# A change to a kernel

A Trainium2 kernel in raw Bass for eight cores. Each change is traced through the code before it is run; then its result is given, and at the end why.

## The inputs

From the reference program:

~~~python
D_MODEL = 1024
BATCH = 4
SEQ = 4096
DEPTH = 1
N_META = 16
CONV_WIDTH = D_MODEL
CONV_KERNEL = 31
POOL_WIDTH = D_MODEL
POOL_WINDOWS = (2, 4, 8, 16)
N_POOL_GROUPS = len(POOL_WINDOWS)
POOL_GROUP_DIM = POOL_WIDTH // N_POOL_GROUPS
N_BRANCHES = 2
D_FF = int(math.ceil(8 * D_MODEL / 3 / 256) * 256)
D_IN = 2 * CONV_WIDTH + POOL_WIDTH + N_BRANCHES * D_MODEL
RMS_EPS = 1e-6
LN_EPS = 1e-5
kernel_name = "hybrid_conv_pool_gated_encoder_block"
def setup_inputs(seed: int = 0) -> dict:
    key = jax.random.key(seed)
    ks = jax.random.split(key, 24)
    f32 = jnp.float32
    L, D = DEPTH, D_MODEL
    def nrm(k, shape, fan_in):
        return jax.random.normal(k, shape, f32) * (fan_in ** -0.5)
    def gain(k, shape):
        return 1.0 + 0.05 * jax.random.normal(k, shape, f32)
    return {
        "x": jax.random.normal(ks[0], (BATCH, SEQ, D), f32),
        "meta_tokens": jax.random.normal(ks[1], (N_META, D), f32),
        "g_mix": gain(ks[2], (L, D)),
        "w_in": nrm(ks[3], (L, D, D_IN), D),
        "b_gate": 0.02 * jax.random.normal(ks[4], (L, N_BRANCHES * D), f32),
        "w_dw": nrm(ks[5], (L, CONV_KERNEL, CONV_WIDTH), CONV_KERNEL),
        "b_dw": 0.02 * jax.random.normal(ks[6], (L, CONV_WIDTH), f32),
        "ln_g": gain(ks[7], (L, CONV_WIDTH)),
        "ln_b": 0.02 * jax.random.normal(ks[8], (L, CONV_WIDTH), f32),
        "w_conv_out": nrm(ks[9], (L, CONV_WIDTH, D), CONV_WIDTH),
        "w_pool": nrm(ks[10], (L, N_POOL_GROUPS, POOL_GROUP_DIM, POOL_GROUP_DIM), POOL_GROUP_DIM),
        "pool_scale": gain(ks[11], (L, POOL_WIDTH)),
        "w_pool_out": nrm(ks[12], (L, POOL_WIDTH, D), POOL_WIDTH),
        "w_o": nrm(ks[13], (L, D, D), D),
        "g_ffn": gain(ks[14], (L, D)),
        "w_ffn_gate": nrm(ks[15], (L, D, D_FF), D),
        "w_ffn_up": nrm(ks[16], (L, D, D_FF), D),
        "w_ffn_down": nrm(ks[17], (L, D_FF, D), D_FF),
        "g_final": gain(ks[18], (D,)),
    }
~~~

## The kernel

This version passes the check below.

~~~python
import collections
import numpy as np
import concourse.bass as bass
import concourse.mybir as mybir
from concourse.bass_utils import run_bass_kernel_spmd
F32 = mybir.dt.float32
BF16 = mybir.dt.bfloat16
ALU = mybir.AluOpType
AF = mybir.ActivationFunctionType
D = 1024
KC = 8
SEQ = 4096
BATCH = 4
NMETA = 16
DFF = 2816
NFC = DFF // 128
NCORES = 8
TOK = 2048
TT = 512
NB = TOK // TT
HALO = 16
PH = 4
NPC = 5
PW = 416
EXT = NPC * PW
HE = EXT // PH
HP = PW // PH
NG = 16
KW = 31
WINS = (2, 4, 8, 16)
RMS_EPS = 1e-6
LN_EPS = 1e-5
NSLOT = 9
PIECES = ((0, 256), (256, 256), (512, 256), (768, 416), (1184, 448), (1632, 448))
START = """q00 q01 q03 q02 a00 a01 a02 a03 S0 q11 n00 q10 n01 a10 q12 q13 a11 a12 t00 a13 t02 S1 t01 q23 n10 t03
q21 q22 n11 t04 q20 t12 a21 a20 t15 t05 a22 a23 t10 S2 q33 q30 q31 t11 q32 n20 t13 n21 a30 t14 t16 t06 t21 t22 t23
t26 a31 a32 t07 a33 S3 q43 t24 q42 q40 n30 n31 q41 a40 a41 q53 t25 q51 t17 t27 t20 t30 a42 t31 t32 a43 q52 t33 S4
a51 q50 n40 n41 a50 t34 t35 t36 t37 a52 a53 t40 t41 t42 S5 t43 t44 n51 n50 w0 t45 t46 t47 t50 t51 t52 t53 t54 t55
t56 t57"""
NX = len(PIECES)
RW = TT + 5
HALVES = ((0, 1024), (1024, 1024))
S_W = 1040
GRAN = 32
QSTRIDE = 1 << 22
PSUM_BASE = 1 << 21
(PC_BGA, PC_BGB, PC_PSC, PC_GMIX, PC_GFFN, PC_GFIN) = range(0, 48, 8)
PC_BDW, PC_LNG, PC_LNB = 48, 80, 112
PC_COLS = 144
class Prod:
    def __init__(self, sem):
        self.sem = sem
        self.count = 0
class Rec(Prod):
    def __init__(self, name, sem, is_pe=False):
        super().__init__(sem)
        self.name = name
        self.is_pe = is_pe
        self.ops = []
        self.waited = {}
class Sched:
    def __init__(self):
        self.bases = {}
        self.lw = {}
        self.rd = {}
        self.gcache = {}
    def gran(self, ap):
        name = ap.tensor.name
        if name not in self.bases:
            return ()
        key = (name, ap.offset, tuple(ap.ap), str(ap.dtype))
        g = self.gcache.get(key)
        if g is not None:
            return g
        base, row = self.bases[name]
        esz = mybir.dt.size(ap.dtype)
        prow, pcnt = [int(v) for v in list(ap.ap)[0]]
        p0 = (int(ap.offset) * esz) // row
        off = (int(ap.offset) * esz) % row
        pstep = max(1, prow * esz // row)
        quads = range(p0 // 32, (p0 + (pcnt - 1) * pstep) // 32 + 1)
        dims = [(int(s), int(c)) for (s, c) in list(ap.ap)[1:]] or [(1, 1)]
        ls, lc = dims[-1]
        span = ((lc - 1) * abs(ls) + 1) * esz
        offs = [off]
        for (s, c) in dims[:-1]:
            if s == 0 or c == 1:
                continue
            offs = [o + i * s * esz for o in offs for i in range(c)]
        gs = set()
        for o in offs:
            lo = (base + o) // GRAN
            hi = (base + o + span - 1) // GRAN + 1
            for q in quads:
                gs.update(range(lo + q * QSTRIDE, hi + q * QSTRIDE))
        g = frozenset(gs)
        self.gcache[key] = g
        return g
    def _deps(self, rg, wg, prod, val):
        deps = {}
        def upd(p, v):
            if deps.get(p, 0) < v:
                deps[p] = v
        lw, rd = self.lw, self.rd
        for g in rg:
            w = lw.get(g)
            if w is not None:
                upd(*w)
        for g in wg:
            w = lw.get(g)
            if w is not None:
                upd(*w)
            r = rd.get(g)
            if r:
                for p, v in r.items():
                    upd(p, v)
        for g in rg:
            r = rd.get(g)
            if r is None:
                rd[g] = {prod: val}
            else:
                r[prod] = val
        for g in wg:
            lw[g] = (prod, val)
            rd[g] = None
        return deps
    def _waits(self, rec, deps):
        for p, v in deps.items():
            if p is rec:
                if rec.is_pe:
                    continue
                assert v <= rec.count, "self-dependency on unsignaled op"
            if rec.waited.get(p, 0) >= v:
                continue
            rec.waited[p] = v
            rec.ops.append(("wait", p.sem, v))
    def _sets(self, reads, writes, xr, xw):
        rg = set(xr)
        for a in reads:
            rg.update(self.gran(a))
        wg = set(xw)
        for a in writes:
            wg.update(self.gran(a))
        return rg, wg
    def op(self, rec, fn, reads, writes, signal=True):
        rg, wg = self._sets(reads, writes, (), ())
        deps = self._deps(rg, wg, rec, rec.count + 1)
        self._waits(rec, deps)
        rec.ops.append(("ins", fn, signal))
        if signal:
            rec.count += 1
    def dma(self, rec, dsem, out_ap, in_ap, xr=(), xw=(), val=None):
        rg, wg = self._sets([in_ap], [out_ap], xr, xw)
        if val is None:
            val = dsem.count + 16
        deps = self._deps(rg, wg, dsem, val)
        if deps.get(dsem) == val:
            del deps[dsem]
        self._waits(rec, deps)
        rec.ops.append(("dma", out_ap, in_ap, dsem.sem))
        dsem.count += 16
    def wait_prod(self, rec, prod, val=None):
        val = prod.count if val is None else val
        if val > 0 and rec.waited.get(prod, 0) < val:
            rec.waited[prod] = val
            rec.ops.append(("wait", prod.sem, val))
def replay(e, rec):
    for o in rec.ops:
        if o[0] == "wait":
            e.wait_ge(o[1], o[2])
        elif o[0] == "ins":
            r = o[1](e)
            if o[2]:
                r.then_inc(rec.sem, 1)
        else:
            e.dma_start(out=o[1], in_=o[2]).then_inc(o[3], 16)
def build_nc():
    nc = bass.Bass("TRN2", target_bir_lowering=False)
    S = Sched()
    def din(name, shape, dt=F32):
        return nc.dram_tensor(name, list(shape), dt, kind="ExternalInput")
    xp_d = din("xp", [128, KC * EXT])
    xr_d = din("xr", [NB, 128, KC * TT])
    w_in = din("w_in", [40, 128, 1024])
    w_co = din("w_conv_out", [8, 128, 1024])
    w_pl = din("w_pool", [4, 128, 512])
    w_po = din("w_pool_out", [8, 128, 1024])
    w_o = din("w_o", [8, 128, 1024])
    w_fg = din("w_ffn_gate", [NFC, 128, 1024])
    w_fu = din("w_ffn_up", [NFC, 128, 1024])
    w_fd = din("w_ffn_down", [8, 128, NFC * 128])
    pc_d = din("pc", [128, PC_COLS])
    ic_d = din("invc", [128, 32])
    cw_d = din("cw", [NG, 128, 768])
    pm_d = din("pmask", [128, 128])
    out_d = nc.dram_tensor("out", [NB, 128, KC * TT], F32, kind="ExternalOutput")
    h1_d = nc.dram_tensor("h1d", [NB, 128, KC * TT], F32, kind="Internal")
    a_d = nc.dram_tensor("ad", [KC, 128, PH, HE], BF16, kind="Internal")
    base0 = (nc.sbuf_base + 63) // 64 * 64
    top = nc.sbuf_top
    cur = [base0]
    uid = [0]
    def at(name, shape, dt, off):
        uid[0] += 1
        t = nc.alloc_sbuf_tensor_at(f"{name}", list(shape), dt, offset=off)
        row = int(np.prod(shape[1:])) * mybir.dt.size(dt)
        assert off + row <= top, (name, off + row, top)
        S.bases[t.name] = (off, row)
        return t
    def reserve(nbytes):
        off = cur[0]
        cur[0] += (nbytes + 63) // 64 * 64
        assert cur[0] <= top, (cur[0], top)
        return off
    def alloc(name, shape, dt):
        return at(name, shape, dt, reserve(int(np.prod(shape[1:])) * mybir.dt.size(dt)))
    pc = alloc("pc_s", [128, PC_COLS], F32)
    ones = alloc("ones_s", [128, 128], F32)
    invc = alloc("invc_s", [128, 32], F32)
    eps = alloc("eps_s", [128, 2], F32)
    tmp8 = alloc("tmp8", [128, 8], F32)
    hb = alloc("hb", [128, 16], F32)
    oA = reserve(KC * EXT * 2)
    oB = reserve(KC * EXT * 4)
    oM = reserve(KC * TOK * 2)
    oW = reserve(16896)
    oS = reserve(NSLOT * 2048)
    NZT = 21
    oZ = reserve(NZT * 2048)
    uT = at("uT", [128, KC, PH, HE], BF16, oA)
    psb = [at(f"psb{c}", [128, EXT], F32, oB + c * EXT * 4) for c in range(KC)]
    sqx = at("sqx", [128, KC, EXT], F32, oB)
    mT = at("mT", [128, KC, PH, TT], BF16, oM)
    slot = [at(f"wslot{i}", [128, 1024], BF16, oS + i * 2048) for i in range(NSLOT)]
    slotf = [at(f"wslotf{i}", [128, 512], F32, oS + i * 2048) for i in range(NSLOT)]
    dcell = [at(f"d{c}", [128, 2, 4, 256], F32, oB + c * EXT * 4) for c in range(KC)]
    cell = [at(f"cell{c}", [128, 2, 4, 2, 256], BF16, oB + c * EXT * 4) for c in range(KC)]
    actT = [[cell[c][:, b // 2, 2 * (b % 2):2 * (b % 2) + 2, 1, :] for b in range(NB)] for c in range(KC)]
    mrg = [[cell[c][:, b // 2, 2 * (b % 2):2 * (b % 2) + 2, 0, :] for b in range(NB)] for c in range(KC)]
    def dpair(g):
        return dcell[g // 2][:, :, 2 * (g % 2):2 * (g % 2) + 2, :].rearrange("p h g x -> p h (g x)")
    def dpart(g, h):
        return dcell[g // 2][:, h, 2 * (g % 2):2 * (g % 2) + 2, :]
    acc_s = at("acc_s", [128, 2, 2, 256], F32, oW)
    acc_q = at("acc_q", [128, 2, 2, 256], F32, oW + 4096)
    cw = [at(f"cw{i}", [128, 2, 3, 4, 32], BF16, oW + 12288 + i * 1536) for i in range(3)]
    weff = at("weff", [128, KC, 1024], BF16, oW)
    xoffs = [oM, oM + 256 * 32, oM + 512 * 32, oZ, oZ + 416 * 32, oW]
    xb = [at(f"xb{i}", [128, KC, n], F32, o) for i, ((_, n), o) in enumerate(zip(PIECES, xoffs))]
    z = oZ
    RB = 16 * HE
    rep = [at(f"rep{i}", [128, 8, HE], BF16, o) for i, o in
           enumerate((z, z + RB, oB + 6 * EXT * 4, oB + 7 * EXT * 4, z + 24064, z + 32384))]
    z += 2 * RB
    dsq = [at("dsq0", [128, 2, 2, 256], F32, z), at("dsq1", [128, 2, 2, 256], F32, oW + 8192)]
    z += 4096
    sg = [at(f"sg{i}", [128, PW], F32, z + i * PW * 4) for i in range(2)]
    z += 2 * PW * 4
    aT = [at(f"aT{i}", [128, PH, HE], BF16, z + i * EXT * 2) for i in range(2)]
    z += 2 * EXT * 2
    s1 = at("s1", [128, S_W], F32, z)
    s2 = at("s2", [128, S_W], F32, z + S_W * 4)
    z += 2 * S_W * 4
    cw.append(at("cw3", [128, 2, 3, 4, 32], BF16, z))
    z += 1536
    pmask = at("pmask_s", [128, 128], F32, z)
    z += 512
    assert z <= oZ + NZT * 2048, (z - oZ, NZT * 2048)
    zt = [at(f"zt{i}", [128, TT], F32, oZ + i * 2048) for i in range(NZT)]
    h1b = [at("h1b0", [128, KC, TT], F32, oM), at("h1b1", [128, KC, TT], F32, oM + 16384),
           at("h1b2", [128, KC, TT], F32, oZ + 16384), at("h1b3", [128, KC, TT], F32, oW)]
    sq1 = [at(f"sq1_{i}", [128, TT], F32, oZ + i * 2048) for i in range(3)]
    ac1 = [at(f"ac1_{i}", [128, TT], F32, oZ + 6144 + i * 2048) for i in range(2)]
    sgf = [at(f"sgf{i}", [128, TT], F32, oZ + 10240 + i * 2048) for i in range(3)]
    vT = at("vT", [128, KC, TOK], BF16, oA)
    foff = [oM + i * 4096 for i in range(8)] + [oW + i * 4096 for i in range(4)] + \
           [oB + i * 4096 for i in range(10)]
    fT = [at(f"fT{j}", [128, TOK], BF16, foff[j]) for j in range(NFC)]
    FDB = NFC * 128 * 2
    fdoff = [oB + 40960 + i * FDB for i in range(4)] + [oZ + 16384 + i * FDB for i in range(4)]
    assert fdoff[3] + FDB <= oM and fdoff[7] + FDB <= oZ + NZT * 2048 + 2048
    wfd = [at(f"wfd{c}", [128, NFC, 128], BF16, fdoff[c]) for c in range(KC)]
    h2b = [at("h2b0", [128, KC, TT], F32, oA), at("h2b1", [128, KC, TT], F32, oA + 16384),
           at("h2b2", [128, KC, TT], F32, oS)]
    psum = []
    for i in range(8):
        t = nc.alloc_psum_tensor(f"ps{i}", [128, 512], F32)
        S.bases[t.name] = (PSUM_BASE * GRAN + i * 2048, 2048)
        psum.append(t)
    ring = [0]
    def nb():
        b = ring[0]
        ring[0] = (b + 1) % 6
        return psum[b]
    def sem(name):
        return nc.alloc_semaphore(name)
    PE = Rec("pe", sem("s_pe"), is_pe=True)
    ACT = Rec("act", sem("s_act"))
    DVE = Rec("dve", sem("s_dve"))
    POOL = Rec("pool", sem("s_pool"))
    SP = Rec("sp", sem("s_sp"))
    def dsem(name):
        return Prod(sem(name))
    cst = dsem("d_const")
    pcs = dsem("d_pc")
    cw_sem = [dsem(f"d_cw{i}") for i in range(4)]
    pms = dsem("d_pmask")
    slot_sem = [dsem(f"d_slot{i}") for i in range(NSLOT)]
    x_sem = [dsem(f"d_x{i}") for i in range(NX)]
    rep_sem = [dsem(f"d_rep{i}") for i in range(6)]
    ad_sem = [dsem(f"d_ad{i}") for i in range(4)]
    rg_sem = [dsem(f"d_rg{i}") for i in range(2 * KC)]
    h1_sem = [dsem(f"d_h1{i}") for i in range(NB)]
    sp_sem = [dsem(f"d_sp{i}") for i in range(NB)]
    fd_sem = [dsem(f"d_fd{i}") for i in range(KC)]
    h2_sem = [dsem(f"d_h2{i}") for i in range(3)]
    out_sem = dsem("d_out")
    def mm(out, lhsT, rhs, start, stop, signal=None):
        S.op(PE, lambda e: e.matmul(out, lhsT=lhsT, rhs=rhs, start=start, stop=stop),
             [lhsT, rhs], [out], signal=stop if signal is None else signal)
    def act(out, in_, func, bias=None, scale=1.0):
        kw = {}
        reads = [in_]
        if bias is not None:
            kw["bias"] = bias
            reads.append(bias)
        if not isinstance(scale, float):
            reads.append(scale)
        S.op(ACT, lambda e: e.activation(out=out, in_=in_, func=func, scale=scale, **kw), reads, [out])
    def tt(eng, out, a, b, op):
        S.op(eng, lambda e: e.tensor_tensor(out=out, in0=a, in1=b, op=op), [a, b], [out])
    def ts(eng, out, a, s, op):
        S.op(eng, lambda e: e.tensor_scalar(out=out, in0=a, scalar1=s, scalar2=None, op0=op),
             [a] + ([] if isinstance(s, float) else [s]), [out])
    def cp(eng, out, a):
        S.op(eng, lambda e: e.tensor_copy(out=out, in_=a), [a], [out])
    def ts2(eng, out, a, s, s2_, op0, op1):
        S.op(eng, lambda e: e.tensor_scalar(out=out, in0=a, scalar1=s, scalar2=s2_, op0=op0, op1=op1), [a, s], [out])
    def stt(eng, out, a, s, b, op0, op1):
        S.op(eng, lambda e: e.scalar_tensor_tensor(out=out, in0=a, scalar=s, in1=b, op0=op0, op1=op1),
             [a, b] + ([] if isinstance(s, float) else [s]), [out])
    def pcc(col, c):
        return pc[:, col + c:col + c + 1]
    wl = []
    for c in range(KC):
        wl.append((f"pool{c}", w_in.ap()[16 + c], False))
    for c in range(KC):
        wl.append((f"val{c}", w_in.ap()[c], False))
        wl.append((f"gate{c}", w_in.ap()[8 + c], False))
    def wl_gate(n, c):
        wl.append((f"g{n}{c}", w_in.ap()[(24 if n == "A" else 32) + c], False))
    def wl_po(n):
        wl.append((f"po{n}", w_po.ap()[n], False))
    wl_gate("A", 0)
    wl_gate("A", 1)
    wl_gate("B", 0)
    for g in range(4):
        wl.append((f"wpl{g}", w_pl.ap()[g], True))
    wl_po(0)
    wl_po(1)
    wl_gate("B", 1)
    for n in range(2, KC):
        wl_po(n)
    def wl_co(c):
        wl.append((f"co{c}", w_co.ap()[c], False))
    wl_gate("A", 2)
    wl_co(0)
    wl_gate("B", 2)
    wl_co(1)
    for c in range(3, KC):
        wl_gate("A", c)
        wl_gate("B", c)
        wl_co(c - 1)
    wl_co(7)
    for c in range(KC):
        wl.append((f"wo{c}", w_o.ap()[c], False))
    for j in range(NFC):
        wl.append((f"fg{j}", w_fg.ap()[j], False))
        wl.append((f"fu{j}", w_fu.ap()[j], False))
    free = collections.deque(range(NSLOT))
    wnext = [0]
    whome = {}
    def load_one():
        name, src, raw = wl[wnext[0]]
        wnext[0] += 1
        s = free.popleft()
        whome[name] = s
        dst = slotf[s][:] if raw else slot[s][:]
        S.dma(POOL, slot_sem[s], dst, src)
    def prefetch():
        while free and wnext[0] < len(wl):
            load_one()
    def w(name, k=None, n0=None, n1=None):
        s = whome[name]
        if k is None:
            return slot[s][:, n0:n1]
        return slot[s][:, k * 128:(k + 1) * 128]
    def release(*names):
        for n in names:
            free.append(whome.pop(n))
        prefetch()
    bg = collections.deque()
    def pump(n):
        for _ in range(n):
            if bg:
                bg.popleft()()
    def pump_until(done, key):
        while key not in done:
            bg.popleft()()
    def x_load(p):
        o, n = PIECES[p]
        S.dma(SP if p == 0 else POOL, x_sem[p], xb[p][:].rearrange("p k t -> p (k t)"), xp_d.ap()[:, KC * o:KC * (o + n)])
    x_load(0)
    S.dma(SP, pcs, pc[:], pc_d.ap())
    S.dma(SP, cst, invc[:], ic_d.ap())
    for p in range(NX):
        if p:
            x_load(p)
        if p < 4:
            load_one()
            load_one()
    prefetch()
    S.op(DVE, lambda e: e.memset(ones[:], 1.0 / D), [], [ones[:]])
    S.op(DVE, lambda e: e.memset(eps[:, 0:1], RMS_EPS), [], [eps[:, 0:1]])
    S.op(DVE, lambda e: e.memset(eps[:, 1:2], LN_EPS), [], [eps[:, 1:2]])
    e_rms, e_ln = eps[:, 0:1], eps[:, 1:2]
    act(tmp8[:, 0:1], e_rms, AF.Ln, bias=e_rms)
    def par(ap):
        return ap.rearrange("p (e x) -> p e x", e=PH)
    def alt(ap):
        return ap.rearrange("p (x e) -> p e x", e=PH)
    def two(ap):
        return ap.rearrange("p (f x) -> p f x", f=2)
    def square(p, h):
        o, n = PIECES[p]
        dst, x = sqx[:, 2 * h:2 * h + 2, o:o + n], xb[p][:, 2 * h:2 * h + 2, :]
        if p == 0 and h >= 2:
            tt(DVE, dst, x, x, ALU.mult)
        else:
            act(dst, x, AF.Square)
    def add_squares(p, i):
        o, n = PIECES[p]
        a_, b_, w_ = ((0, 2, 2), (4, 6, 2), (0, 4, 2), (0, 1, 1))[i]
        dst = sqx[:, a_:a_ + w_, o:o + n]
        tt(DVE, dst, dst, sqx[:, b_:b_ + w_, o:o + n], ALU.add)
    def s1_stat(p):
        o, n = PIECES[p]
        st = psum[6][:, 0:n]
        mm(st, ones[:], sqx[:, 0, o:o + n], True, True)
        act(st, st, AF.Ln, bias=e_rms)
        act(psum[7][:, 0:n], st, AF.Exp, scale=-0.5)
    def s1_norm(p, h):
        o, n = PIECES[p]
        for k in range(4 * h, 4 * h + 4):
            stt(DVE, uT[:, k, :, o // PH:(o + n) // PH], par(xb[p][:, k, :]), pcc(PC_GMIX, k), par(psum[7][:, 0:n]),
                ALU.mult, ALU.mult)
    def pool_tile(p, c):
        o, n = PIECES[p]
        b = nb()
        for k in range(KC):
            mm(par(b[:, 0:n]), w(f"pool{c}", k), uT[:, k, :, o // PH:(o + n) // PH], k == 0, k == KC - 1)
        act(alt(psb[c][:, o:o + n]), par(b[:, 0:n]), AF.Copy)
        if p == NX - 1:
            release(f"pool{c}")
    win_done = set()
    def windows(c, ti):
        g = c // 2
        wd = WINS[g]
        out = []
        t0, n = HALVES[ti]
        lo = t0 + HALO - wd // 2
        width = n + wd - 1
        step, tgl = 1, 0
        src = psb[c][:, lo:lo + width]
        m = mT[:, c, :, t0 // PH:(t0 + n) // PH]
        own = alt(psb[c][:, HALO + t0:HALO + t0 + n])
        if wd == 2:
            out.append(lambda: (tt(DVE, m, alt(src[:, 0:n]), own, ALU.subtract),
                                win_done.add(c) if ti else None))
            return out
        while step < wd:
            nw = width - step
            dst = (s1, s2)[tgl][:, 0:nw]
            out.append(lambda dst=dst, a=src[:, 0:nw], b=src[:, step:step + nw]:
                       tt(DVE, dst, a, b, ALU.add))
            src, width = dst, nw
            step *= 2
            tgl ^= 1
        assert width == n
        def fin(src=src):
            stt(DVE, m, alt(src), 1.0 / wd, own, ALU.mult, ALU.subtract)
            if ti:
                tt(DVE, tmp8[:], src[:, n - 8:n], invc[:, g * 8:(g + 1) * 8], ALU.mult)
                tt(DVE, mT[:, c, :, TOK // PH - 8 // PH:TOK // PH], alt(tmp8[:]),
                   alt(psb[c][:, HALO + TOK - 8:HALO + TOK]), ALU.subtract)
                win_done.add(c)
        out.append(fin)
        return out
    for t in START.split():
        k, p, i = t[0], int(t[1]), int(t[2:] or 0)
        if k == "q":
            square(p, i)
        elif k == "a":
            add_squares(p, i)
        elif k == "S":
            s1_stat(p)
        elif k == "n":
            s1_norm(p, i)
        elif k == "t":
            pool_tile(p, i)
            pump(1)
        else:
            for c in (6, 7):
                bg.extend(windows(c, 0))
    S.dma(SP, pms, pmask[:], pm_d.ap())
    ts(DVE, hb[:], pc[:, PC_BGA:PC_BGA + 16], 0.5, ALU.mult)
    for c in (6, 7):
        bg.extend(windows(c, 1))
    for c in range(6):
        for h in range(2):
            bg.extend(windows(c, h))
    def load_cw(g):
        S.dma(POOL, cw_sem[g % 4], cw[g % 4][:].rearrange("p i q j m -> p (i q j m)"), cw_d.ap()[g])
    def vg(c):
        for p in range(NPC):
            sl = slice(p * HP, (p + 1) * HP)
            bv, bg_ = nb(), nb()
            for k in range(KC):
                mm(par(bg_[:, 0:PW]), w(f"gate{c}", k), uT[:, k, :, sl], k == 0, k == KC - 1)
            for k in range(KC):
                mm(par(bv[:, 0:PW]), w(f"val{c}", k), uT[:, k, :, sl], k == 0, k == KC - 1)
            s_ = sg[p % 2][:]
            act(s_, bg_[:, 0:PW], AF.Sigmoid)
            tt(DVE, aT[c % 2][:, :, sl], par(bv[:, 0:PW]), par(s_), ALU.mult)
            if p == 2:
                a_out(c, 0, 3 * HP)
            pump(1)
        a_out(c, 3 * HP, HE)
        release(f"gate{c}", f"val{c}")
    def a_out(c, lo, hi):
        h = 0 if lo == 0 else 1
        S.dma(POOL, ad_sem[2 * (c % 2) + h], a_d.ap()[c][:, :, lo:hi], aT[c % 2][:, :, lo:hi], xw=[("ad", c, h)])
    def rix(g):
        return g % 2 + (4 if g // 2 == KC - 1 else 2 * (g // 2 % 2))
    def im2col(c):
        if c == 1:
            pump_until(win_done, 6)
            pump_until(win_done, 7)
        for h in range(2):
            S.wait_prod(SP, ad_sem[2 * (c % 2) + h], 16 * (c // 2 + 1))
        for i in range(2):
            r_i = rix(2 * c + i)
            tot = rep_sem[r_i].count + 16 * 8
            for j in range(8):
                src = bass.AP(a_d, (128 * c + 64 * i + 8 * j) * EXT, [[1, 4], [HE, 32], [1, RW]])
                S.dma(SP, rep_sem[r_i], rep[r_i][:, j, 0:RW], src, val=tot)
    def hgx(t):
        return t[:].rearrange("p h g x -> p h (g x)")
    def flat(t):
        return t[:].rearrange("p h g x -> p (h g x)")
    def conv(c):
        pump_until(win_done, c)
        for g in (2 * c, 2 * c + 1):
            for i in range(2):
                ps = nb()
                for q, x0 in enumerate((0, 4, 5)):
                    for j in range(4):
                        o = ps[32 * j:32 * j + 32, :]
                        lt = cw[g % 4][:, i, q, j, :]
                        r_ = rep[rix(g)][:, 4 * i + j, x0:x0 + TT]
                        S.op(PE, lambda e, o=o, lt=lt, r_=r_, q=q, j=j: e.matmul(
                            o, lhsT=lt, rhs=r_, start=(q == 0), stop=(q == 2), tile_position=(0, 32 * j)),
                            [lt, r_], [o], signal=(q == 2 and j == 3))
                bd = pcc(PC_BDW, 2 * g + i)
                act(dcell[g // 2][:, :, 2 * (g % 2) + i, :], two(ps[:]), AF.Identity, bias=bd)
                act((acc_q if g == 0 else dsq[g % 2])[:, :, i, :], two(ps[:]), AF.Square, bias=bd)
            if g == 1:
                tt(DVE, hgx(acc_s), dpair(0), dpair(1), ALU.add)
            elif g > 1:
                tt(DVE, hgx(acc_s), hgx(acc_s), dpair(g), ALU.add)
            if g > 0:
                tt(DVE, flat(acc_q), flat(acc_q), flat(dsq[g % 2]), ALU.add)
            pump(2)
            if g + 4 < NG:
                load_cw(g + 4)
    vg(0)
    im2col(0)
    for g in range(4):
        load_cw(g)
    vg(1)
    im2col(1)
    for c in range(2, KC):
        vg(c)
        conv(c - 2)
        if c == KC - 1:
            pump(len(bg))
        im2col(c)
    zfree = collections.deque(range(NZT))
    def ztile():
        return zfree.popleft()
    def tile_mm(wname, rhs, weff_c=None):
        b = nb()
        for k in range(KC):
            lhsT = w(wname, k) if weff_c is None else weff[:, k, weff_c * 128:(weff_c + 1) * 128]
            mm(two(b[:]), lhsT, rhs(k), k == 0, k == KC - 1)
        return b
    def u_rhs(b):
        x0 = HALO // PH + 256 * (b // 2)
        return lambda k: uT[:, k, 2 * (b % 2):2 * (b % 2) + 2, x0:x0 + 256]
    sA = {}
    t2 = {}
    def A(c, b):
        ps = tile_mm(f"gA{c}", u_rhs(b))
        i = sA[c, b] = ztile()
        act(zt[i][:], ps[:], AF.Tanh, bias=hb[:, c:c + 1], scale=0.5)
    def Bm(c, b):
        ps = tile_mm(f"gB{c}", u_rhs(b))
        i = t2[c, b] = ztile()
        act(zt[i][:], ps[:], AF.Tanh, bias=hb[:, KC + c:KC + c + 1], scale=0.5)
    def P(c, b):
        ps = tile_mm(None, lambda k: mT[:, k, 2 * (b % 2):2 * (b % 2) + 2, 256 * (b // 2):256 * (b // 2) + 256],
                     weff_c=c)
        i = t2[c, b]
        stt(DVE, zt[i][:], zt[i][:], 1.0, ps[:], ALU.add, ALU.mult)
    def C(c, b):
        ps = tile_mm(f"co{c}", lambda k: actT[k][b])
        i, j = sA.pop((c, b)), t2.pop((c, b))
        stt(DVE, zt[i][:], zt[i][:], 1.0, ps[:], ALU.add, ALU.mult)
        tt(DVE, mrg[c][b], two(zt[i][:]), two(zt[j][:]), ALU.add)
        zfree.append(i)
        zfree.append(j)
    zfree = collections.deque(range(NZT))
    conv(6)
    for c in range(2):
        for b in range(NB):
            A(c, b)
            pump(2)
        release(f"gA{c}")
    conv(7)
    pump(len(bg))
    ln_ids = []
    def ln_stat():
        pm, pq = psum[6], psum[7]
        for acc, ps in ((acc_s, pm), (acc_q, pq)):
            tt(DVE, acc[:, :, 0, :], acc[:, :, 0, :], acc[:, :, 1, :], ALU.add)
            mm(two(ps[:]), pmask[:], acc[:, :, 0, :], True, True)
        ln_ids.append(ztile())
        ln_ids.append(ztile())
        var, mean = zt[ln_ids[0]][:], zt[ln_ids[1]][:]
        act(mean, pm[:], AF.Copy)
        act(var, pm[:], AF.Square)
        tt(DVE, var, pq[:], var, ALU.subtract)
    def ln_rstd():
        var = zt[ln_ids[0]][:]
        act(var, var, AF.Ln, bias=e_ln)
        act(psum[7][:], var, AF.Exp, scale=-0.5)
        zfree.append(ln_ids[0])
    def half2(t, h):
        ap = t[:, 256 * h:256 * h + 256]
        return bass.AP(ap.tensor, ap.offset, [list(ap.ap)[0], [0, 2], [1, 256]])
    def silu(h, c):
        for q in range(4):
            G = 4 * c + q
            act(cell[c][:, h, q, 0, :], dcell[c][:, h, q, :], AF.Silu, bias=pcc(PC_LNB, G), scale=pcc(PC_LNG, G))
        for q in range(4):
            S.dma(SP, rg_sem[h * KC + c], cell[c][32 * q:32 * q + 32, h, :, 1, :], cell[c][:, h, q, 0, :], val=64)
    def ln_steps(h):
        far = [g for g in range(NG) if (g % 3 if h else g % 2)]
        sent = [0]
        def send(n):
            mean = half2(zt[ln_ids[1]], h)
            while sent[0] < min(n, len(far)):
                d = dpart(far[sent[0]], h)
                tt(POOL, d, d, mean, ALU.subtract)
                sent[0] += 1
        def step(g):
            send(sum(f <= g + 4 for f in far))
            d = dpart(g, h)
            if g not in far:
                tt(DVE, d, d, half2(psum[6], h), ALU.subtract)
            tt(DVE, d, d, half2(psum[7], h), ALU.mult)
            if h and g == NG - 1:
                zfree.append(ln_ids[1])
            if g >= 4 and g % 2 == 0:
                silu(h, g // 2 - 2)
        return [lambda g=g: step(g) for g in range(NG)] + [lambda: silu(h, KC - 2), lambda: silu(h, KC - 1)]
    def wps(g, km):
        return slot[whome[f"wpl{g}"]][:, km * 512:km * 512 + 256]
    def wps_scale(g):
        for km in range(2):
            src = slotf[whome[f"wpl{g}"]][:, km * 256:(km + 1) * 256]
            if WINS[g] == 2:
                ts2(POOL, wps(g, km), src, pcc(PC_PSC, 2 * g + km), 0.5, ALU.mult, ALU.mult)
            else:
                ts(POOL, wps(g, km), src, pcc(PC_PSC, 2 * g + km), ALU.mult)
    def fold(g):
        for ki in range(2):
            for h in range(2):
                ps = nb()
                for km in range(2):
                    mm(ps[:], wps(g, km)[:, ki * 128:(ki + 1) * 128],
                       w(f"po{2 * g + km}", None, h * 512, (h + 1) * 512), km == 0, km == 1)
                dst = weff[:, 2 * g + ki, h * 512:(h + 1) * 512]
                if h:
                    cp(DVE, dst, ps[:])
                else:
                    act(dst, ps[:], AF.Copy)
        release(f"wpl{g}", f"po{2 * g}", f"po{2 * g + 1}")
    for g in range(4):
        wps_scale(g)
    Bm(0, 0)
    Bm(0, 1)
    Bm(0, 2)
    ln_stat()
    Bm(0, 3)
    release("gB0")
    ln_rstd()
    bg.extend(ln_steps(0))
    bg.extend(ln_steps(1))
    def B1(b):
        Bm(1, b)
        pump(2)
    fold(0)
    pump(2)
    B1(0)
    B1(1)
    fold(1)
    pump(2)
    B1(2)
    fold(2)
    pump(2)
    B1(3)
    release("gB1")
    fold(3)
    pump(2)
    for c in range(2):
        for b in range(NB):
            P(c, b)
            pump(1)
    for b in range(NB):
        A(2, b)
        pump(2)
    def BP(c, b):
        while not zfree:
            pump(1)
        Bm(c, b)
        P(c, b)
        pump(1)
    C(0, 0)
    BP(2, 0)
    C(0, 1)
    BP(2, 1)
    C(1, 0)
    pump(2)
    C(1, 1)
    BP(2, 2)
    BP(2, 3)
    release("gA2", "gB2")
    pump(len(bg))
    C(0, 2)
    C(0, 3)
    release("co0")
    C(1, 2)
    C(1, 3)
    release("co1")
    for c in range(3, KC):
        for b in range(NB):
            A(c, b)
            Bm(c, b)
            P(c, b)
            C(c - 1, b)
        release(f"gA{c}", f"gB{c}", f"co{c - 1}")
    def x_res(eng, b):
        S.dma(eng, h1_sem[b], h1b[b][:].rearrange("p k t -> p (k t)"), xr_d.ap()[b])
    x_res(POOL, 0)
    for b in range(NB):
        C(7, b)
    release("co7")
    S.wait_prod(SP, slot_sem[whome["wo7"]])
    for b in (1, 2, 3):
        x_res(SP, b)
    def sumsq(src, n, c, eng, w_=TT):
        a = ac1[n % 2][:, 0:w_]
        if c == 0:
            act(a, src, AF.Square)
        else:
            q = sq1[c % 3][:, 0:w_]
            act(q, src, AF.Square)
            tt(eng, a, a, q, ALU.add)
    def rms_stat(n, w_=TT, last=None):
        mm(psum[6][:, 0:w_], ones[:], ac1[n % 2][:, 0:w_], True, last is None)
        if last is not None:
            mm(psum[6][:, 0:w_], ones[:], last, False, True)
        t = sq1[0][:, 0:w_]
        act(t, psum[6][:, 0:w_], AF.Ln, bias=e_rms)
        act(psum[7][:, 0:w_], t, AF.Exp, scale=-0.5)
    def v_norm(b, c):
        h = h1b[b]
        stt(DVE, vT[:, c, b * TT:(b + 1) * TT], h[:, c, :], pcc(PC_GFFN, c), psum[7][:], ALU.mult, ALU.mult)
        if c < KC - 1:
            return
        S.dma(SP, sp_sem[b], h1_d.ap()[b], h[:].rearrange("p k t -> p (k t)"))
    for b in range(NB):
        for c in range(KC):
            ps = nb()
            for k in range(KC):
                mm(two(ps[:]), w(f"wo{c}", k), mrg[k][b], k == 0, k == KC - 1)
            h = h1b[b][:, c, :]
            stt(DVE, h, ps[:], 0.5, h, ALU.mult, ALU.add)
            sumsq(h, b, c, POOL)
            if b == NB - 1:
                release(f"wo{c}")
            if b > 1:
                v_norm(b - 2, c)
            if c == KC - 1 and b > 0:
                rms_stat(b - 1)
    def gu(j, b):
        tok = slice(b * TT, (b + 1) * TT)
        pg, pu = nb(), nb()
        for k in range(KC):
            mm(pg[:], w(f"fg{j}", k), vT[:, k, tok], k == 0, k == KC - 1)
        for k in range(KC):
            mm(pu[:], w(f"fu{j}", k), vT[:, k, tok], k == 0, k == KC - 1)
        s_ = sgf[(j * NB + b) % 3][:]
        act(s_, pg[:], AF.Silu)
        tt(DVE, fT[j][:, tok], pu[:], s_, ALU.mult)
    for c in range(KC):
        v_norm(2, c)
    for j in range(2):
        for b in range(2):
            gu(j, b)
    rms_stat(3)
    for c in range(KC):
        v_norm(3, c)
    gu(0, 2)
    gu(1, 2)
    gu(0, 3)
    release("fg0", "fu0")
    gu(1, 3)
    release("fg1", "fu1")
    for j in range(2, NFC):
        for b in range(NB):
            gu(j, b)
        release(f"fg{j}", f"fu{j}")
        if j < 2 + KC:
            c = j - 2
            S.dma(POOL, fd_sem[c], wfd[c][:].rearrange("p j m -> p (j m)"), w_fd.ap()[c])
    def h2_load(b):
        q = b % 3
        S.wait_prod(SP, sp_sem[b])
        S.dma(SP, h2_sem[q], h2b[q][:].rearrange("p k t -> p (k t)"), h1_d.ap()[b])
    for b in range(3):
        h2_load(b)
    def out_norm(b, o, w_):
        h = h2b[b % 3]
        for c in range(KC):
            x = h[:, c, o:o + w_]
            stt(DVE, x, x, pcc(PC_GFIN, c), psum[7][:, 0:w_], ALU.mult, ALU.mult)
            if w_ < TT and c % 2:
                S.dma(SP, out_sem, out_d.ap()[b].rearrange("p (k t) -> p k t", k=KC)[:, c - 1:c + 1, o:o + w_],
                      h[:, c - 1:c + 1, o:o + w_])
        if w_ == TT:
            S.dma(SP, out_sem, out_d.ap()[b], h[:].rearrange("p k t -> p (k t)"))
    parts = [(0, 0, TT), (1, 0, TT), (2, 0, TT), (3, 0, 256), (3, 256, 256)]
    for n, (b, o, w_) in enumerate(parts):
        for c in range(KC):
            ps = nb()
            for j in range(NFC):
                mm(ps[:, 0:w_], wfd[c][:, j, :], fT[j][:, b * TT + o:b * TT + o + w_], j == 0, j == NFC - 1)
            x = h2b[b % 3][:, c, o:o + w_]
            tt(DVE, x, ps[:, 0:w_], x, ALU.add)
            if n == 4 and c == KC - 1:
                act(sq1[c % 3][:, 0:w_], x, AF.Square)
            else:
                sumsq(x, n, c, DVE, w_)
            if c == 1 and n > 0:
                pb, po, pw_ = parts[n - 1]
                rms_stat(n - 1, pw_)
                out_norm(pb, po, pw_)
                if n == 1:
                    h2_load(3)
    rms_stat(4, 256, sq1[(KC - 1) % 3][:, 0:256])
    out_norm(3, 256, 256)
    S.wait_prod(SP, out_sem)
    assert wnext[0] == len(wl) and not bg
    with nc.Block() as block:
        @block.tensor
        def _(e):
            replay(e, PE)
        @block.scalar
        def _(e):
            replay(e, ACT)
        @block.vector
        def _(e):
            replay(e, DVE)
        @block.gpsimd
        def _(e):
            replay(e, POOL)
        @block.sync
        def _(e):
            replay(e, SP)
    return nc
def _cols(wm, n):
    k = wm.shape[0] // 128
    return np.ascontiguousarray(wm.reshape(k, 128, n, 128).transpose(2, 1, 0, 3)).reshape(n, 128, k * 128)
def _host_inputs(inputs):
    f32 = np.float32
    x = np.asarray(inputs["x"], f32)
    meta = np.asarray(inputs["meta_tokens"], f32)
    def arr(name):
        return np.asarray(inputs[name], f32)[0]
    def fm(v):
        return np.asarray(v, f32).reshape(KC, 128).T
    pc = np.zeros((128, PC_COLS), f32)
    bg = arr("b_gate")
    for col, v in ((PC_BGA, bg[:D]), (PC_BGB, bg[D:]), (PC_PSC, arr("pool_scale")), (PC_GMIX, arr("g_mix")),
                   (PC_GFFN, arr("g_ffn")), (PC_GFIN, np.asarray(inputs["g_final"], f32))):
        pc[:, col:col + 8] = fm(v)
    for col, v in ((PC_BDW, arr("b_dw")), (PC_LNG, arr("ln_g")), (PC_LNB, arr("ln_b"))):
        pc[:, col:col + 2 * NG] = np.repeat(v.reshape(2 * NG, 32), PH, 1).T
    wdw = arr("w_dw").reshape(KW, NG, 2, 4, 8)
    cw = np.zeros((NG, 4, 8, PH, 2, 3, 4, 8, PH), f32)
    for q in range(3):
        for a in range(4):
            if q == 2 and a < 3:
                continue
            for pi in range(PH):
                for po in range(PH):
                    tap = PH * (4 * q + a if q < 2 else 8) + pi - 1 - po
                    if 0 <= tap < KW:
                        for ch in range(8):
                            cw[:, a, ch, pi, :, q, :, ch, po] = wdw[tap, :, :, :, ch]
    pmask = np.zeros((128, 128), f32)
    for e in range(PH):
        pmask[e::PH, e::PH] = 1.0 / D
    T = SEQ + NMETA
    w_pool = arr("w_pool")
    shared = {
        "w_in": _cols(arr("w_in"), 40),
        "w_conv_out": _cols(arr("w_conv_out"), 8),
        "w_pool": np.ascontiguousarray(
            w_pool.transpose(0, 2, 1).reshape(4, 2, 128, 256).transpose(0, 2, 1, 3)).reshape(4, 128, 512),
        "w_pool_out": np.ascontiguousarray(arr("w_pool_out")).reshape(8, 128, 1024),
        "w_o": _cols(arr("w_o"), 8),
        "w_ffn_gate": _cols(arr("w_ffn_gate"), NFC),
        "w_ffn_up": _cols(arr("w_ffn_up"), NFC),
        "w_ffn_down": _cols(arr("w_ffn_down"), 8),
        "pc": pc, "pmask": pmask, "cw": cw.reshape(NG, 128, 768),
    }
    maps = []
    for core in range(NCORES):
        b, half = core // 2, core % 2
        xe = np.zeros((EXT, D), f32)
        if half == 0:
            xe[0:HALO] = meta[NMETA - HALO:NMETA]
            xe[HALO:] = x[b, 0:EXT - HALO]
        else:
            xe[0:HALO + TOK] = x[b, TOK - HALO:SEQ]
        invc = np.zeros((128, 32), f32)
        for g, w in enumerate(WINS):
            left = w // 2
            right = w - 1 - left
            for jj in range(8):
                if half == 0:
                    cnt = w
                else:
                    t = T - 8 + jj
                    cnt = min(t + right + 1, T) - max(t - left, 0)
                invc[:, g * 8 + jj] = 1.0 / cnt
        m = dict(shared)
        m["xp"] = np.concatenate(
            [xe[o:o + n].reshape(n // PH, PH, KC, 128).transpose(3, 2, 1, 0).reshape(128, KC * n) for o, n in PIECES], 1)
        m["xr"] = np.ascontiguousarray(
            xe[HALO:HALO + TOK].reshape(2, 256, 2, 2, KC, 128).transpose(0, 2, 5, 4, 3, 1)).reshape(NB, 128, KC * TT)
        m["invc"] = invc
        maps.append(m)
    return maps
def _gather(results, core):
    o = np.asarray(results[core]["out"]).reshape(2, 2, 128, KC, 2, 256)
    return o.transpose(0, 5, 1, 4, 3, 2).reshape(TOK, D)
_NC_CACHE = {}
def kernel(**inputs):
    maps = _host_inputs(inputs)
    if "nc" not in _NC_CACHE:
        _NC_CACHE["nc"] = build_nc()
    nc = _NC_CACHE["nc"]
    res = run_bass_kernel_spmd(nc, maps, core_ids=list(range(NCORES)))
    out = np.empty((BATCH, SEQ, D), np.float32)
    for core in range(NCORES):
        b, half = core // 2, core % 2
        out[b, half * TOK:(half + 1) * TOK] = _gather(res.results, core)
    return out
~~~

## The check

Each version is built for the chip and then run in the instruction-level simulator with its race detector on. The run must end, and the outputs must be finite and agree with the reference within bounds. A version can fail by a data race, a semaphore race, a deadlock, NaN or inf, wrong values, a read of memory that it has not written, or a refusal by the build. The simulator fills memory that was never written with NaN and refuses most reads of bytes that still belong to an earlier tile.

## Change 1, to the kernel above

~~~diff
--- before.py
+++ after.py
@@ -228,8 +228,8 @@
     NZT = 21
     oZ = reserve(NZT * 2048)
     uT = at("uT", [128, KC, PH, HE], BF16, oA)
-    psb = [at(f"psb{c}", [128, EXT], F32, oB + c * EXT * 4) for c in range(KC)]
-    sqx = at("sqx", [128, KC, EXT], F32, oB)
+    psb = [at(f"psb{c}", [128, PH, HE], F32, oB + c * EXT * 4) for c in range(KC)]
+    sqx = at("sqx", [128, KC, PH, HE], F32, oB)
     mT = at("mT", [128, KC, PH, TT], BF16, oM)
     slot = [at(f"wslot{i}", [128, 1024], BF16, oS + i * 2048) for i in range(NSLOT)]
     slotf = [at(f"wslotf{i}", [128, 512], F32, oS + i * 2048) for i in range(NSLOT)]
@@ -258,8 +258,8 @@
     z += 2 * PW * 4
     aT = [at(f"aT{i}", [128, PH, HE], BF16, z + i * EXT * 2) for i in range(2)]
     z += 2 * EXT * 2
-    s1 = at("s1", [128, S_W], F32, z)
-    s2 = at("s2", [128, S_W], F32, z + S_W * 4)
+    s1 = at("s1", [128, PH, S_W // PH], F32, z)
+    s2 = at("s2", [128, PH, S_W // PH], F32, z + S_W * 4)
     z += 2 * S_W * 4
     cw.append(at("cw3", [128, 2, 3, 4, 32], BF16, z))
     z += 1536
@@ -431,9 +431,12 @@
         return ap.rearrange("p (x e) -> p e x", e=PH)
     def two(ap):
         return ap.rearrange("p (f x) -> p f x", f=2)
+    def sq(k, w_, p):
+        o, n = PIECES[p]
+        return sqx[:, k:k + w_, :, o // PH:(o + n) // PH]
     def square(p, h):
         o, n = PIECES[p]
-        dst, x = sqx[:, 2 * h:2 * h + 2, o:o + n], xb[p][:, 2 * h:2 * h + 2, :]
+        dst, x = sq(2 * h, 2, p), xb[p][:, 2 * h:2 * h + 2, :].rearrange("p k (e x) -> p k e x", e=PH)
         if p == 0 and h >= 2:
             tt(DVE, dst, x, x, ALU.mult)
         else:
@@ -441,12 +444,12 @@
     def add_squares(p, i):
         o, n = PIECES[p]
         a_, b_, w_ = ((0, 2, 2), (4, 6, 2), (0, 4, 2), (0, 1, 1))[i]
-        dst = sqx[:, a_:a_ + w_, o:o + n]
-        tt(DVE, dst, dst, sqx[:, b_:b_ + w_, o:o + n], ALU.add)
+        dst = sq(a_, w_, p)
+        tt(DVE, dst, dst, sq(b_, w_, p), ALU.add)
     def s1_stat(p):
         o, n = PIECES[p]
         st = psum[6][:, 0:n]
-        mm(st, ones[:], sqx[:, 0, o:o + n], True, True)
+        mm(par(st), ones[:], sqx[:, 0, :, o // PH:(o + n) // PH], True, True)
         act(st, st, AF.Ln, bias=e_rms)
         act(psum[7][:, 0:n], st, AF.Exp, scale=-0.5)
     def s1_norm(p, h):
@@ -459,7 +462,7 @@
         b = nb()
         for k in range(KC):
             mm(par(b[:, 0:n]), w(f"pool{c}", k), uT[:, k, :, o // PH:(o + n) // PH], k == 0, k == KC - 1)
-        act(alt(psb[c][:, o:o + n]), par(b[:, 0:n]), AF.Copy)
+        act(psb[c][:, :, o // PH:(o + n) // PH], par(b[:, 0:n]), AF.Copy)
         if p == NX - 1:
             release(f"pool{c}")
     win_done = set()
@@ -467,32 +470,42 @@
         g = c // 2
         wd = WINS[g]
         out = []
-        t0, n = HALVES[ti]
-        lo = t0 + HALO - wd // 2
-        width = n + wd - 1
-        step, tgl = 1, 0
-        src = psb[c][:, lo:lo + width]
-        m = mT[:, c, :, t0 // PH:(t0 + n) // PH]
-        own = alt(psb[c][:, HALO + t0:HALO + t0 + n])
+        n = 256
+        x0 = HALO // PH + n * ti
+        p = psb[c]
+        m = mT[:, c, :, n * ti:n * ti + n]
+        own = p[:, :, x0:x0 + n]
+        def add(o, a, b_, op=ALU.add):
+            return lambda: tt(DVE, o, a, b_, op)
         if wd == 2:
-            out.append(lambda: (tt(DVE, m, alt(src[:, 0:n]), own, ALU.subtract),
+            out.append(add(m[:, 1:4, :], p[:, 0:3, x0:x0 + n], own[:, 1:4, :], ALU.subtract))
+            out.append(lambda: (tt(DVE, m[:, 0, :], p[:, 3, x0 - 1:x0 - 1 + n], own[:, 0, :], ALU.subtract),
                                 win_done.add(c) if ti else None))
             return out
-        while step < wd:
-            nw = width - step
-            dst = (s1, s2)[tgl][:, 0:nw]
-            out.append(lambda dst=dst, a=src[:, 0:nw], b=src[:, step:step + nw]:
-                       tt(DVE, dst, a, b, ALU.add))
-            src, width = dst, nw
-            step *= 2
-            tgl ^= 1
-        assert width == n
+        lo = {4: 1, 8: 1, 16: 2}[wd]
+        wa = n + {4: 1, 8: 2, 16: 4}[wd]
+        b0 = x0 - lo
+        out.append(add(s1[:, 0:3, 0:wa], p[:, 0:3, b0:b0 + wa], p[:, 1:4, b0:b0 + wa]))
+        out.append(add(s1[:, 3, 0:wa], p[:, 3, b0:b0 + wa], p[:, 0, b0 + 1:b0 + 1 + wa]))
+        if wd == 4:
+            out.append(add(s2[:, 2:4, 0:n], s1[:, 0:2, 1:1 + n], s1[:, 2:4, 1:1 + n]))
+            out.append(add(s2[:, 0:2, 0:n], s1[:, 2:4, 0:n], s1[:, 0:2, 1:1 + n]))
+            src = s2[:, :, 0:n]
+        else:
+            wc = wa - 1
+            out.append(add(s2[:, 0:2, 0:wc], s1[:, 0:2, 0:wc], s1[:, 2:4, 0:wc]))
+            out.append(add(s2[:, 2:4, 0:wc], s1[:, 2:4, 0:wc], s1[:, 0:2, 1:1 + wc]))
+            out.append(add(s1[:, :, 0:wc - 1], s2[:, :, 0:wc - 1], s2[:, :, 1:wc]))
+            src = s1[:, :, 0:n]
+            if wd == 16:
+                out.append(add(s2[:, :, 0:n], s1[:, :, 0:n], s1[:, :, 2:2 + n]))
+                src = s2[:, :, 0:n]
         def fin(src=src):
-            stt(DVE, m, alt(src), 1.0 / wd, own, ALU.mult, ALU.subtract)
+            stt(DVE, m, src, 1.0 / wd, own, ALU.mult, ALU.subtract)
             if ti:
-                tt(DVE, tmp8[:], src[:, n - 8:n], invc[:, g * 8:(g + 1) * 8], ALU.mult)
-                tt(DVE, mT[:, c, :, TOK // PH - 8 // PH:TOK // PH], alt(tmp8[:]),
-                   alt(psb[c][:, HALO + TOK - 8:HALO + TOK]), ALU.subtract)
+                t8 = par(tmp8[:])
+                tt(DVE, t8, src[:, :, n - 2:n], par(invc[:, g * 8:(g + 1) * 8]), ALU.mult)
+                tt(DVE, mT[:, c, :, TT - 2:TT], t8, own[:, :, n - 2:n], ALU.subtract)
                 win_done.add(c)
         out.append(fin)
         return out
@@ -552,7 +565,7 @@
             r_i = rix(2 * c + i)
             tot = rep_sem[r_i].count + 16 * 8
             for j in range(8):
-                src = bass.AP(a_d, (128 * c + 64 * i + 8 * j) * EXT, [[1, 4], [HE, 32], [1, RW]])
+                src = bass.AP(a_d, (128 * c + 64 * i + 8 * j) * EXT, [[HE, 32], [1, 4], [1, RW]])
                 S.dma(SP, rep_sem[r_i], rep[r_i][:, j, 0:RW], src, val=tot)
     def hgx(t):
         return t[:].rearrange("p h g x -> p h (g x)")
@@ -919,7 +932,7 @@
     for col, v in ((PC_BDW, arr("b_dw")), (PC_LNG, arr("ln_g")), (PC_LNB, arr("ln_b"))):
         pc[:, col:col + 2 * NG] = np.repeat(v.reshape(2 * NG, 32), PH, 1).T
     wdw = arr("w_dw").reshape(KW, NG, 2, 4, 8)
-    cw = np.zeros((NG, 4, 8, PH, 2, 3, 4, 8, PH), f32)
+    cw = np.zeros((NG, 8, PH, 4, 2, 3, 4, 8, PH), f32)
     for q in range(3):
         for a in range(4):
             if q == 2 and a < 3:
@@ -929,7 +942,7 @@
                     tap = PH * (4 * q + a if q < 2 else 8) + pi - 1 - po
                     if 0 <= tap < KW:
                         for ch in range(8):
-                            cw[:, a, ch, pi, :, q, :, ch, po] = wdw[tap, :, :, :, ch]
+                            cw[:, ch, pi, a, :, q, :, ch, po] = wdw[tap, :, :, :, ch]
     pmask = np.zeros((128, 128), f32)
     for e in range(PH):
         pmask[e::PH, e::PH] = 1.0 / D
@@ -966,7 +979,7 @@
                 else:
                     t = T - 8 + jj
                     cnt = min(t + right + 1, T) - max(t - left, 0)
-                invc[:, g * 8 + jj] = 1.0 / cnt
+                invc[:, g * 8 + 2 * (jj % PH) + jj // PH] = 1.0 / cnt
         m = dict(shared)
         m["xp"] = np.concatenate(
             [xe[o:o + n].reshape(n // PH, PH, KC, 128).transpose(3, 2, 1, 0).reshape(128, KC * n) for o, n in PIECES], 1)
~~~

### Trace

**Step 1, the hunks.**
- `psb`, `sqx`: the free axis becomes [PH, HE]; bytes and bases are unchanged.
- `s1`, `s2`: [PH, 260] at the same bytes.
- `sq`, `square`, `add_squares`, `s1_stat`: phase-major views of `sqx`; the stat matmul goes into bank 6.
- `pool_tile`: the ACT copy writes `psb` phase-major.
- `windows`: rewritten by phase over `psb`, `s1`, `s2`, `mT`, `tmp8`, `invc`; more thunks in `bg`.
- `im2col`: the DRAM source dims are swapped to [32],[4],[RW].
- Host `cw`: axes reordered to (ch, pi, a).
- Host `invc`: columns permuted.

**Step 2, statistics.** EXT = 2080 and HE = 520. The pieces divided by 4 are 64, 64, 64, 104, 112, 112, which sum to 520. The host packs each piece with `transpose(3, 2, 1, 0)`, so a k row of `xb` runs (e x). `"p k (e x) -> p k e x"` matches `sq(2 * h, 2, p)`, shape [128, 2, 4, 64] for piece 0 and [128, 2, 4, 112] for piece 5. `par(st)` takes phase e, column x from `sqx[:, 0, :, ...]`, so bank 6 holds (e x) as before. `s1_norm` reads `par(psum[7][:, 0:n])` against `par(xb...)`. The orders agree, and n is at most 448, one bank.

**Step 3, are three free dims legal for ACT and DVE?** `add_squares` now passes steps [2080, 2], [520, 4], [1, n/4] to a tensor_tensor. The Trainium skill's page on DVE scalar operands gives that instruction three 3-D patterns. Its SBUF page says that partitions come from dim 0 and a channel count, leaving the step/count pairs for later dims. Three free dims fit. ACT has a four-pair layout at most in that account. The last two dims of `sqx` do not merge when the slice is partial, and they need not.

**Step 4, do `psb` and `sqx` collide?** Both sit at `oB + c * EXT * 4`. `psb[c][:, :, o//4:...]` covers exactly the bytes of `sqx[c]` for the same piece. In START, all q, a, S of a piece precede its t tokens. `gran` expands every outer dim (`offs = [o + i * s * esz ...]`). A phase row is 2080 bytes = 65 granules, and piece starts are at 256, 512, 768, 1184, 1632 bytes, all multiples of 32. The ACT copy therefore waits for PE's read of `sqx[:, 0]` and DVE's adds on real granules. That overlap is ordered.

**Step 5, window 2.** Old: psb[t-1] - psb[t]. New, for e = 1..3: `p[:, 0:3, x0:x0 + n]` minus `own[:, 1:4, :]`. For e = 0: phase 3 at x0 - 1, which is 3 for ti = 0 and 259 for ti = 1. Both are the token before. The factor 0.5 stays in `wps_scale`. `win_done.add` hangs on the second thunk, after the first in the deque.

**Step 6, window 4.** `s1[e, i]` is the pair sum at token 4(b0 + i) + e; phase 3 uses `p[:, 0, b0 + 1:...]`. The window starts at t - 2. For e = 2, 3 that is phase e - 2 in the same column: `s1[:, 0:2, 1:1 + n] + s1[:, 2:4, 1:1 + n]`, with b0 = x0 - 1. For e = 0, 1 it is phase e + 2 one column back: `s1[:, 2:4, 0:n] + s1[:, 0:2, 1:1 + n]`. wa = 257 is the highest column read plus one.

**Step 7, windows 8 and 16.** The four-sum in `s2`: phases 0, 1 add phases 2, 3 of the same column; phases 2, 3 add phases 0, 1 of the next. For 8: wa = 258, wc = 257, and `s1[:, :, 0:256]` = s2[i] + s2[i+1] begins at t - 4, since b0 = x0 - 1. For 16: wa = 260, wc = 259, `s1` gets 258 columns, and `s1[i] + s1[i+2]` reads through column 257. It starts at t - 8, since b0 = x0 - 2. wa = 260 equals `S_W // PH`, so no row is overrun. Every phase of each read column has been written.

**Step 8, range of the `psb` reads.** ti = 0, window 16: columns 2..261, and phase 0 up to 262. At `w0`, t36 and t37 have already been issued, so `psb[6]` and `psb[7]` hold columns below 296. ti = 1: b0 = 258, columns to 517, phase 0 to 518, below 520. All reads are inside written data.

**Step 9, the tail.** jj = 4x + e for the last eight tokens. The host stores `2 * (jj % PH) + jj // PH`, that is 2e + x, and `par` of eight columns reads element 2e + x. `src[:, :, n - 2:n]`, `own[:, :, n - 2:n]` and `mT[:, c, :, TT - 2:TT]` are all [128, 4, 2]. jj = 5 gives index 3 and e = 1, x = 1, as needed. Half 0 holds 1/w everywhere. `tmp8` is written and then read on DVE; `_waits` adds the DVE semaphore wait, because a self-dependency is skipped only for `is_pe`. The same wait covers every chain through `s1` and `s2`, which the VectorE page demands for a same-engine read-after-write.

**Step 10, thunk counts.** Per half: 2, 5, 6, 7 against 1, 3, 4, 5. After `w0` eleven t tokens pump 11 of 14 thunks; the rest stay ahead of `windows(c, 1)`. Could `rep[2]` be loaded over an unread `psb[6]`? `im2col(1)` runs `pump_until(win_done, 6)` and then 7. `dcell[c]` over `psb[c]` is guarded by `pump_until(win_done, c)` in `conv`. `rep[5]` covers `s1` and `s2`, and `pump(len(bg))` empties the queue before `im2col(7)`. Even a late thunk would be caught by those lines. All waits point back to operations recorded earlier, so no cycle arises. The lambdas bind their arguments through `add`, and `m`, `p`, `own` are local to each call.

**Step 11, im2col and `cw`.** The source dims [HE, 32], [1, 4], [1, 517] give partition (ch*4 + pi)*4 + a, because EXT = 4·HE. The host array (8, PH, 4) flattens the same way, and `cw[:, ch, pi, a, :, q, :, ch, po]` leaves (NG, 2, 4), equal to `wdw[tap, :, :, :, ch]`. The last column is 3 + 516 = 519, inside the row. The count is 128 × 517, as for the destination. With 32 outermost the DMA uses 16 engines instead of 4; readers wait for `tot`, the full count of all eight DMAs, so a partial count cannot release PE. The write to `a_d` is still awaited on `ad_sem` for both parts.

**Step 12, leftovers.** Any flat use of `psb`, `s1` or `s2` left? `pool_tile` and `windows` are the only users. `HALVES` is unused but harmless. `sq` shadows nothing, and `mT` keeps its phase-major layout for `P`.

**Step 13, weighing.** No fault was found in order, range, layout or arithmetic. The riskiest new access is the shifted read `p[:, 0, b0 + 1:b0 + 1 + wa]`, closed by 258 + 1 + 260 = 519 ≤ 520. Next is the three-free-dim tensor_tensor, closed by the three 3-D patterns. The forecast is a pass, with a small remainder for a builder rule on those patterns.

Verdict before the run: it passes the check (chance of passing: 90 in 100).

### Result

The version passed the check.

## Why change 1 passed

A near version read memory that it had not written, or went out of bounds:

~~~text
RuntimeError: Attempt to read data for sbuf tensor sqx_58 (id: 21) accessed memory that's potentially conflicting with
  - psb4_54 (line 205, 
~~~

From that version to this one:

~~~diff
--- before.py
+++ after.py
@@ -230,5 +230,5 @@
     uT = at("uT", [128, KC, PH, HE], BF16, oA)
     psb = [at(f"psb{c}", [128, PH, HE], F32, oB + c * EXT * 4) for c in range(KC)]
-    sqx = at("sqx", [128, KC, EXT], F32, oB)
+    sqx = at("sqx", [128, KC, PH, HE], F32, oB)
     mT = at("mT", [128, KC, PH, TT], BF16, oM)
     slot = [at(f"wslot{i}", [128, 1024], BF16, oS + i * 2048) for i in range(NSLOT)]
@@ -432,7 +432,10 @@
     def two(ap):
         return ap.rearrange("p (f x) -> p f x", f=2)
+    def sq(k, w_, p):
+        o, n = PIECES[p]
+        return sqx[:, k:k + w_, :, o // PH:(o + n) // PH]
     def square(p, h):
         o, n = PIECES[p]
-        dst, x = sqx[:, 2 * h:2 * h + 2, o:o + n], xb[p][:, 2 * h:2 * h + 2, :]
+        dst, x = sq(2 * h, 2, p), xb[p][:, 2 * h:2 * h + 2, :].rearrange("p k (e x) -> p k e x", e=PH)
         if p == 0 and h >= 2:
             tt(DVE, dst, x, x, ALU.mult)
@@ -442,10 +445,10 @@
         o, n = PIECES[p]
         a_, b_, w_ = ((0, 2, 2), (4, 6, 2), (0, 4, 2), (0, 1, 1))[i]
-        dst = sqx[:, a_:a_ + w_, o:o + n]
-        tt(DVE, dst, dst, sqx[:, b_:b_ + w_, o:o + n], ALU.add)
+        dst = sq(a_, w_, p)
+        tt(DVE, dst, dst, sq(b_, w_, p), ALU.add)
     def s1_stat(p):
         o, n = PIECES[p]
         st = psum[6][:, 0:n]
-        mm(st, ones[:], sqx[:, 0, o:o + n], True, True)
+        mm(par(st), ones[:], sqx[:, 0, :, o // PH:(o + n) // PH], True, True)
         act(st, st, AF.Ln, bias=e_rms)
         act(psum[7][:, 0:n], st, AF.Exp, scale=-0.5)
~~~

`psb[c]` and `sqx[:, c]` sit on the same bytes from `oB + c * EXT * 4`, so the layout of one decides what the other destroys. With both as [PH, HE], `pool_tile` for piece p writes only columns `o // PH:(o + n) // PH` of each phase row. Those are exactly the bytes that held that piece's squares. START puts every q, a and S of a piece before its t tokens, so the squares are finished with.

The near version kept `sqx` flat and had `psb` phase-major. There t04 writes flat elements 0-63, 520-583, 1040-1103 and 1560-1623 of `psb4`. Flat piece 2 is elements 512-767. START runs q22, then t04, then a21: a21 reads chunks 4 and 5 of piece 2, and 520-583 of chunk 4 are already pooled values. The message names `sqx` read against `psb4`; that the reader is a21 is likely, since the message shows no operand range.

The deciding rule comes from the message and the description of the check: most reads of bytes now belonging to another tensor are refused, this one among them. `S.gran` cannot help there, because it orders the overlapping accesses in recorded order, and that order itself overwrites live squares. The starting kernel was protected by both tensors being flat. The `sq` helper, and `par(st)` with the matching `sqx` slice, restore the match.

The trace in hindsight. The forecast was right. Step 4 decided it: "covers exactly the bytes of `sqx[c]` for the same piece", together with START's order, is the very property the near version lacked. Recounts agree: piece starts of 256 to 1632 bytes in a 2080-byte phase row, 11 t tokens after `w0` against 14 thunks, `wa` of 257, 258 and 260, and a last exclusive column of 519 within 520. Step 3's open doubt, whether the builder takes the views in `add_squares` and `square`, is settled for the build by the pass; the chip was not run.

To carry over. When one of two tensors aliased on the same bytes changes its layout, recompute which bytes each piece touches in both, and check in issue order that no write for one piece lands on another piece's values that are still to be read.
